# A change to a kernel

A Trainium2 kernel in raw Bass. Each change is traced through the code before it is run; then its result is given, and at the end why.

## The inputs

From the reference program:

~~~python
D_MODEL = 1024
BATCH = 1
SEQ = 256
DEPTH = 2
GRID_W = 64
CTX_LEN = 256
EPS = 1e-6
N_MOD = 6
CONV_W = 4
RG_HEADS = 6
RG_HEAD_DIM = 128
RG_WIDTH = RG_HEADS * RG_HEAD_DIM
RG_C = 8.0
FN_GROUPS = 4
FN_GROUP_DIM = 64
FN_WIDTH = FN_GROUPS * FN_GROUP_DIM
EVEN_IN = 2 * RG_WIDTH + FN_WIDTH
EVEN_MIX = RG_WIDTH + FN_WIDTH
ML_HEADS = 4
ML_HEAD_DIM = 128
ML_WIDTH = ML_HEADS * ML_HEAD_DIM
ML_CHUNK = 128
ML_N_GATES = 2 * 2 * ML_HEADS
ML_COLS = 4 * ML_WIDTH + ML_N_GATES
MLA_HEADS = 8
MLA_NOPE = 64
MLA_ROPE = 32
MLA_V = 64
MLA_Q_LORA = 384
MLA_KV_LORA = 256
MLA_WIDTH = MLA_HEADS * MLA_V
MLA_COLS = MLA_Q_LORA + MLA_KV_LORA + MLA_ROPE
ODD_IN = ML_COLS + MLA_COLS
ODD_MIX = ML_WIDTH + MLA_WIDTH
ATTN_BLOCK = 128
ROPE_THETA = 10000.0
PEER_HEADS = 8
PEER_KEY_DIM = 256
PEER_N_KEYS = 128
PEER_N_EXPERTS = PEER_N_KEYS * PEER_N_KEYS
PEER_TOPK = 16
PEER_BLOCK = 128
N_EVEN = (DEPTH + 1) // 2
N_ODD = DEPTH // 2
kernel_name = "hybrid_rglru_fnet_mlstm_mla_peer_dit"
~~~

The reference program's inputs, by name, type and shape:

~~~text
x: float32 [1, 256, 1024]
c: float32 [1, 1024]
ctx: float32 [1, 256, 1024]
c_ctx: float32 [1024]
mod_w: float32 [2, 1024, 6144]
mod_b: float32 [2, 6144]
norm_mix_g: float32 [2, 1024]
norm_ffn_g: float32 [2, 1024]
ev_w_in: float32 [1, 1024, 1792]
ev_w_out: float32 [1, 1024, 1024]
rg_conv_w: float32 [1, 4, 768]
rg_conv_b: float32 [1, 768]
rg_wa: float32 [1, 2, 6, 128, 128]
rg_ba: float32 [1, 2, 768]
rg_wx: float32 [1, 2, 6, 128, 128]
rg_bx: float32 [1, 2, 768]
rg_lam: float32 [1, 2, 768]
fn_w: float32 [1, 4, 64, 64]
fn_b: float32 [1, 256]
od_w_in: float32 [1, 1024, 2736]
od_w_out: float32 [1, 1024, 1024]
ml_conv_w: float32 [1, 4, 1024]
ml_conv_b: float32 [1, 1024]
ml_gate_b: float32 [1, 16]
ml_head_g: float32 [1, 512]
mla_q_norm_g: float32 [1, 384]
mla_w_uq: float32 [1, 384, 768]
mla_kv_norm_g: float32 [1, 256]
mla_w_ukv: float32 [1, 256, 1024]
peer_w_q: float32 [2, 1024, 2048]
peer_keys: float32 [2, 2, 8, 128, 128]
peer_u: float32 [2, 16384, 1024]
peer_v: float32 [2, 16384, 1024]
final_g: float32 [1024]
~~~

## The kernel

This version passes the check below. Parts that the changes do not touch are left out, as marked.

~~~python
import math
from contextlib import ExitStack
import concourse.bass as bass
import numpy as np
from concourse import mybir
ALU = mybir.AluOpType
ACT = mybir.ActivationFunctionType
F32 = mybir.dt.float32
I32 = mybir.dt.int32
U32 = mybir.dt.uint32
AX = mybir.AxisListType.X
P = 128
D = 1024
KT = D // P
SEG = 256
T = 2 * SEG
# ... lines 17 to 19 left out
RG_H = 6
EV_J = 14
ML_H = 4
# ... lines 23 to 26 left out
PH = 8
NK = 128
TOPK = 16
SLOTS = PH * TOPK
PIECE_J = 4
PIECES = 2 * N_MOD * KT // PIECE_J
MOD_RING = 3
U_RING, V_RING = 8, 4
LAG = 20
NEG = -3.0e38
GATE_ROWS = 100
HALF_ROWS = 36
# ... lines 39 to 51 left out
CONSTS, N_CONSTS = offsets([
    ("ident", P), ("chan_dft", 2, P), ("time_dft", 2, 2, SEG), ("rope_cos", SEG),
    ("rope_sin", SEG), ("rope_swap", QD), ("causal", 2, 2, SEG), ("pick", 2 * ML_H, P),
    ("iota", TOPK)])
EVEN, N_EVEN = offsets([("rg_w", 2, 2, RG_H, P), ("fn_w", 2, 64)])
# ... lines 57 to 73 left out
class Norm:
    def __init__(self, name, sem, src, squares, bank, work, out, tokens, blocks, eps_of=None):
        self.src, self.squares, self.bank, self.work, self.out = src, squares, bank, work, out
# ... lines 77 to 83 left out
    def act_squares(self, act):
        for d in range(self.blocks):
            if d >= 2:
                act.wait_ge(self.summed, d - 1)
            act.activation(self.squares[:, d % 2, 0:self.tokens], self.src(d),
# ... lines 89 to 94 left out
    def dve_mean(self, dve):
        dve.wait_ge(self.summed, self.blocks)
        dve.tensor_scalar(self.work, self.bank, 1.0 / (self.blocks * P), EPS, ALU.mult,
                          ALU.add).then_inc(self.mean, 1)
# ... lines 99 to 101 left out
    def dve_scale(self, dve, steps):
        dve.wait_ge(self.root, 1)
        steps(dve.reciprocal(self.work, self.work))
        for d in range(self.blocks):
            dve.tensor_tensor(self.out(d), self.src(d), self.work, ALU.mult).then_inc(self.scaled, 1)
    def act_affine(self, act, parts, scale, shift):
        for d in range(self.blocks):
            act.wait_ge(self.scaled, d + 1)
            for n, part in enumerate(parts):
# ... lines 111 to 113 left out
                else:
                    last = act.activation(at, at, ACT.Identity, scale=scale(d, n), bias=shift(d, n))
            last.then_inc(self.ready, 1)
def softplus_tail(dve, steps, e, z, z2, p):
    steps(dve.tensor_scalar(z, e, 2.0, None, ALU.add))
    steps(dve.reciprocal(z, z))
# ... lines 120 to 122 left out
    for k in (15, 13, 11, 9, 7, 5, 3):
        steps(dve.scalar_tensor_tensor(out=p, in0=p, scalar=1.0 / k, in1=z2, op0=ALU.add, op1=ALU.mult))
    steps(dve.scalar_tensor_tensor(out=p, in0=p, scalar=1.0, in1=z, op0=ALU.add, op1=ALU.mult))
    steps(dve.tensor_scalar(p, p, 2.0, None, ALU.mult))
def backbone(nc, hT0, cols_in, consts_in, mod_w, ev_in, ev_out, even_in, od, w_uq,
             w_uk, w_uv, od_out, peer_q, peer_keys, peer_u, peer_v, out):
    with ExitStack() as ctx:
# ... lines 130 to 151 left out
        def const(name):
            return field(consts, CONSTS, name)
        ident = const("ident")
# ... lines 155 to 173 left out
        mod_ring, _ = view(early, 0, MOD_RING, KT, PIECE_J * P)
        at = 0
        xpad, at = view(early, at, RG_H, 2, SEG + CONV_W - 1)
        h_fwd, _ = view(early, 0, RG_H, T)
# ... lines 178 to 199 left out
        with nc.Block() as block:
            @block.sync
            def _(sp_eng):
# ... lines 203 to 219 left out
            def _(act):
# ... lines 221 to 223 left out
            def _(dve):
# ... lines 225 to 227 left out
                steps(dve.scalar_tensor_tensor(out=silu[:], in0=silu[:], scalar=1.0, in1=col("cond"),
                                               op0=ALU.add, op1=ALU.mult))
# ... lines 230 to 232 left out
                steps(dve.tensor_tensor(
                    m, mod_ps.rearrange("p (a s) -> p a s", s=2),
                    col("mod_b").rearrange("p l a -> p (l a)").unsqueeze(2).to_broadcast([P, 2 * N_MOD * KT, 2]),
                    ALU.add))
                for l in range(2):
                    for half in range(2):
                        last = dve.scalar_tensor_tensor(
                            out=gain[:, l, half], in0=modc[:, l, 3 * half + 1], scalar=1.0,
                            in1=col("norm_g")[:, l, half].unsqueeze(2).to_broadcast([P, KT, 2]),
                            op0=ALU.add, op1=ALU.mult)
                        last.then_inc(mod_ready, 1)
            @block.tensor
            def _(pe):
# ... lines 246 to 278 left out
        with nc.Block() as block:
            @block.scalar
            def _(act):
# ... lines 282 to 287 left out
                act.activation(sp[:, 1], sp[:, 1], ACT.Exp, scale=-1.0).then_inc(lam_exp, 1)
                act.wait_ge(pads_set, 1)
                for j in range(EV_J):
# ... lines 291 to 295 left out
                    elif j < 2 * RG_H:
# ... lines 297 to 301 left out
                def gates(d):
                    for n in range(2 * RG_H):
# ... lines 304 to 307 left out
                        if kind == 0:
                            act.activation(decay_t[:, h], bank, ACT.Tanh, scale=0.5,
                                           bias=half_b[:, 0, i:i + 1]).then_inc(gate_taken, 1)
                            act.wait_ge(gate_taken, 2 * RG_H * d + n + 1)
                            steps(act.activation(decay_t[:, h], decay_t[:, h], ACT.Tanh,
                                                 scale=sp[:, 7, i:i + 1], bias=sp[:, 7, i:i + 1]))
                        else:
                            act.activation(drive[:, h], bank, ACT.Tanh, scale=0.5,
                                           bias=half_b[:, 1, i:i + 1]).then_inc(gate_taken, 1)
# ... lines 317 to 322 left out
                for n in range(4):
                    j, s = n // 2, n % 2
                    act.wait_ge(fourier_product, 10 + n)
                    act.activation(mixT[:, RG_H + j, segs[s]], ps[:, 5 + n % 2, 0:SEG], ACT.Identity,
                                   bias=col("fn_b")[:, j:j + 1]).then_inc(y_four_ready, 1)
# ... lines 328 to 330 left out
            def _(dve):
# ... lines 332 to 346 left out
                steps(dve.tensor_tensor(sp[:, 4], sp[:, 4], sp[:, 0], ALU.add))
# ... lines 348 to 350 left out
                for h in range(RG_H):
                    dve.wait_ge(taken, h + 1)
                    at = xc[:, h].rearrange("p (s t) -> p s t", s=2)
                    steps(dve.tensor_scalar(at, xpad[:, h, :, 0:SEG], w[:, h, 0:1],
                                            col("rg_conv_b")[:, h:h + 1], ALU.mult, ALU.add))
                    for i in range(1, CONV_W):
                        last = dve.scalar_tensor_tensor(out=at, in0=xpad[:, h, :, i:i + SEG],
                                                        scalar=w[:, h, i:i + 1], in1=at, op0=ALU.mult,
                                                        op1=ALU.add)
# ... lines 360 to 367 left out
                def direction(d):
                    xc_all, out_h = xc[:], (h_fwd if d == 0 else root_t)
                    dve.wait_ge(gate_taken, 2 * RG_H * (d + 1))
                    steps(dve.scalar_tensor_tensor(out=drive, in0=drive, scalar=1.0, in1=xc_all,
                                                   op0=ALU.add, op1=ALU.mult))
                    dve.wait_ge(roots, d + 1)
                    steps(dve.tensor_scalar(decay, decay_t, 1.0, None, ALU.add))
                    steps(dve.reciprocal(decay, decay))
                    steps(dve.tensor_tensor(drive, drive, root_t, ALU.mult))
                    steps(dve.tensor_tensor(drive, drive, decay, ALU.mult))
                    steps(dve.tensor_scalar(decay, decay, 2.0, -1.0, ALU.mult, ALU.add))
                    for h in range(RG_H):
                        if d == 0:
                            steps(dve.tensor_tensor_scan(out=out_h[:, h], data0=decay[:, h],
                                                         data1=drive[:, h], initial=0.0,
                                                         op0=ALU.mult, op1=ALU.add))
                        else:
                            for s, first in ((0, 0.0), (1, out_h[:, h, 0:1])):
                                steps(dve.tensor_tensor_scan(
                                    out=out_h[:, h, segs[s]][:, ::-1], data0=decay[:, h, segs[s]][:, ::-1],
                                    data1=drive[:, h, segs[s]][:, ::-1], initial=first,
                                    op0=ALU.mult, op1=ALU.add))
# ... lines 390 to 392 left out
                for h in range(RG_H):
                    steps(dve.tensor_tensor(root_t[:, h], root_t[:, h], h_fwd[:, h], ALU.add))
                    dve.tensor_tensor(mixT[:, h], root_t[:, h], gate[:, h], ALU.mult).then_inc(mix_ready, 1)
                for n in range(KT):
                    dve.wait_ge(even_out, n + 1)
                    for s in range(2):
                        last = dve.scalar_tensor_tensor(
                            out=hT[:, n, segs[s]], in0=ps[:, BANK[n % 4], segs[s]],
                            scalar=modc[:, 0, 2, n, s:s + 1], in1=hT[:, n, segs[s]], op0=ALU.mult,
                            op1=ALU.add)
                    last.then_inc(even_added, 1)
            @block.tensor
            def _(pe):
# ... lines 406 to 418 left out
                for j in range(2):
                    for m in range(2):
                        last = pe.matmul(ps[:, 5, (2 * j + m) * 64:(2 * j + m) * 64 + 64],
                                         const("chan_dft")[:, m], field(even_w, EVEN, "fn_w")[:, j],
# ... lines 423 to 444 left out
                for n in range(4):
# ... lines 446 to 448 left out
                    for tl in range(2):
                        for m in range(2):
                            last = pe.matmul(ps[:, 5 + n % 2, 0:SEG], xw[:, 2 * s + tl, j, m * P:(m + 1) * P],
                                             const("time_dft")[:, m, tl], start=(tl + m == 0),
# ... lines 453 to 463 left out
                        last = pe.matmul(ps[:, BANK[n % 4], :], w_out[:, k, n * P:(n + 1) * P], mixT[:, k],
                                         start=(k == 0), stop=(k == KT - 1))
                    last.then_inc(even_out, 1)
        even_stack.close()
        end_phase()
        def peer(layer, first_token, tiles):
            name = f"peer{layer}"
            stack = ExitStack()
            def psb(what, shape, dt=F32):
                return stack.enter_context(nc.sbuf_tensor(f"{name}_{what}", shape, dt))
            def psem(what):
                return sem(f"{name}_{what}")
            segments = segs if first_token == 0 else [slice(0, SEG)]
            seg_of = 0 if first_token == 0 else 1
            n_tokens = tiles * P
            w_q = psb("w_q", [P, 4, KT, 4 * P])
            keys = psb("keys", [P, PH, 2, NK])
            u_rows = psb("u_rows", [P, U_RING, D])
            v_rows = psb("v_rows", [P, V_RING, D])
            diag = psb("diag", [P, TOPK, P])
            xs = psb("xs", [P, KT, P])
            q_sb = psb("q", [P, 2, P])
            scores = psb("scores", [P, PH, 2, NK])
            vals = psb("vals", [P, 2, TOPK])
            ids = psb("ids", [P, 2, TOPK], U32)
            ids_f = psb("ids_f", [P, 2, TOPK])
            sums = psb("sums", [P, TOPK, TOPK])
            top = psb("top", [P, TOPK])
            pos = psb("pos", [P, TOPK], U32)
            pair = psb("pair", [P, 2, TOPK], U32)
            pair_f = psb("pair_f", [P, 2, TOPK])
# ... lines 495 to 503 stand in the diff
            w_q_loaded = [psem(f"w_q_loaded{c}") for c in range(4)]
            keys_loaded = psem("keys_loaded")
            u_landed = [psem(f"u_landed{r}") for r in range(U_RING)]
            v_landed = [psem(f"v_landed{r}") for r in range(V_RING)]
            turn = psem("turn")
            pause = psem("pause")
            own = psem("choice_steps")
            dve_steps = psem("dve_steps")
            staged = psem("staged")
            q_product, q_taken = psem("q_product"), psem("q_taken")
            s_product, s_taken = psem("s_product"), psem("s_taken")
            scores_used = psem("scores_used")
            soft_in, soft_out = psem("soft_in"), psem("soft_out")
            expert_ready = psem("expert_ready")
            dots_done = psem("dots_done")
            gelu_in, gelu_out = psem("gelu_in"), psem("gelu_out")
            weight_ready = psem("weight_ready")
            diag_ready = psem("diag_ready")
            v_added = psem("v_added")
            f_ready = psem("f_ready")
            sum_taken = psem("sum_taken")
            y_turned = psem("y_turned")
            y_added = psem("y_added")
            f_tok = ps[:, 0:2, :].rearrange("p a b -> p (a b)")
            acc = ps[:, 2:4, :]
            q_ps, s_ps = ps[:, 4, 0:2 * P], ps[:, 5, 0:2 * NK]
            norm = Norm(f"{name}_norm", sem, lambda d: hT[:, d, first_token:first_token + n_tokens],
                        squares, ps[:, 6, 0:n_tokens], rms[:, 0:n_tokens],
                        lambda d: uT[:, d, first_token:first_token + n_tokens], n_tokens, KT)
            def tokens_of(t):
                return bass.ds(t * P + first_token, P)
            with nc.Block() as block:
                @block.sync
                def _(sp_eng):
# ... lines 538 to 542 left out
                def _(pool):
                    def gather_u(t, s):
                        if s % TOPK == 0:
                            pool.wait_ge(expert_ready, t * PH + (s // TOPK + 1))
                            pool.sem_inc(turn, 1)
                        pool.wait_ge(dots_done, t * SLOTS + (s + 1))
                        pool.sem_inc(turn, 1)
                        pool.indirect_dma_start(
                            out=u_rows[:, s % U_RING, :], out_offset=None, in_=peer_u[layer],
                            in_offset=bass.IndirectOffsetOnAxis(
                                ap=expert[:, s // TOPK, s % TOPK:s % TOPK + 1], axis=0)
                        ).then_inc(u_landed[s % U_RING], 16)
                    def gather_v(t, s):
                        pool.wait_ge(v_added, t * SLOTS + (s + 1 + SLOTS - V_RING))
                        pool.sem_inc(turn, 1)
                        pool.indirect_dma_start(
                            out=v_rows[:, s % V_RING, :], out_offset=None, in_=peer_v[layer],
                            in_offset=bass.IndirectOffsetOnAxis(
                                ap=expert[:, s // TOPK, s % TOPK:s % TOPK + 1], axis=0)
                        ).then_inc(v_landed[s % V_RING], 16)
                    def tile(t, more):
                        for s in range(SLOTS):
                            if s + LAG < SLOTS:
                                gather_u(t, s + LAG)
                            elif more:
                                gather_u(t + 1, s + LAG - SLOTS)
                            gather_v(t, s)
                    for s in range(LAG):
                        gather_u(0, s)
                    with pool.Fori(0, tiles - 1) as t:
                        tile(t, True)
                    tile(tiles - 1, False)
                @block.scalar
                def _(act):
                    norm.act_squares(act)
                    norm.act_root(act)
                    norm.act_affine(act, segments,
                                    lambda d, s: gain[:, layer, 1, d, s + seg_of:s + seg_of + 1],
                                    lambda d, s: modc[:, layer, 3, d, s + seg_of:s + seg_of + 1])
                    def stage(t):
                        act.activation(xs[:], uT[:, :, tokens_of(t)], ACT.Copy).then_inc(staged, 1)
                    def take_q(n):
                        act.wait_ge(q_product, n + 1)
                        act.activation(q_sb[:].rearrange("p a b -> p (a b)"), q_ps, ACT.Copy).then_inc(q_taken, 1)
                    def take_scores(n, h):
# ... lines 588 to 600 stand in the diff
                            act.wait_ge(gelu_in, t * PH + (j + 1))
                            act.activation(gelu_t[:, 1], gelu_t[:, 0], ACT.Tanh, scale=GELU_S).then_inc(gelu_out, 1)
                            for k in range(TOPK):
# ... lines 604 to 615 stand in the diff
                        act.wait_ge(v_added, t * SLOTS + 2 * SLOTS)
                        at = uT[:, :, tokens_of(t)]
                        for half in range(2):
                            last = act.activation(at[:, 4 * half:4 * half + 4, :],
                                                  acc[:, half].rearrange("p (a b) -> p a b", a=4), ACT.Copy)
# ... lines 621 to 631 stand in the diff
                @block.vector
                def _(dve):
                    steps = Steps(dve, dve_steps)
                    dve.sem_inc(dots_done, U_RING)
# ... lines 636 to 677 stand in the diff
                                dve.wait_ge(f_ready, t + 1)
                            for k in range(TOPK):
                                s = j * TOPK + k
                                r = s % U_RING
# ... lines 682 to 701 stand in the diff
                    dve.sem_clear(own)
                    tile(Steps(dve, own), tiles - 1, False)
                    for t in range(tiles):
                        for d in range(KT):
                            dve.wait_ge(y_turned, t * 2 + d // 4 + 1)
                            at = hT[:, d, first_token + t * P:first_token + (t + 1) * P]
                            side = seg_of + t // 2
                            last = dve.scalar_tensor_tensor(
                                out=at, in0=ps[:, 4 + (2 * t + d // 4) % 4, d % 4 * P:d % 4 * P + P],
                                scalar=modc[:, layer, 5, d, side:side + 1], in1=at, op0=ALU.mult,
                                op1=ALU.add)
                            if d % 4 == 3:
                                last.then_inc(y_added, 1)
                @block.tensor
                def _(pe):
                    pe.sem_inc(v_added, SLOTS)
                    pe.sem_inc(sum_taken, 1)
                    norm.pe_sums(pe, ones[:])
                    def query(n, h, free):
                        if free is not None:
                            pe.wait_ge(q_taken, free)
                        for half in range(2):
                            hp = 2 * h + half
                            for k in range(KT):
                                last = pe.matmul(q_ps[:, half * P:half * P + P],
                                                 w_q[:, hp // 4, k, hp % 4 * P:hp % 4 * P + P], xs[:, k],
                                                 start=(k == 0), stop=(k == KT - 1))
                        last.then_inc(q_product, 1)
                    def score(n, h, free):
                        pe.wait_ge(q_taken, n + 1)
                        if free is not None:
                            pe.wait_ge(s_taken, free)
                        for half in range(2):
                            last = pe.matmul(s_ps[:, half * NK:half * NK + NK], q_sb[:, half], keys[:, h, half],
                                             start=True, stop=True)
                        last.then_inc(s_product, 1)
                    def by_token(t):
                        for d in range(KT):
                            last = pe.transpose(f_tok[:, d * P:(d + 1) * P], xs[:, d], ident)
                        last.then_inc(f_ready, 1)
                    def tile(t, more):
                        for j in range(PH):
                            for k in range(TOPK):
                                s = j * TOPK + k
                                r = s % V_RING
                                if s == 0:
                                    pe.wait_ge(sum_taken, t + 1)
                                pe.wait_ge(v_landed[r], t * (16 * SLOTS // V_RING) + 16 * (s // V_RING + 1))
                                pe.wait_ge(diag_ready, t * SLOTS + (s + 1))
                                for half in range(2):
# ... lines 752 to 770 stand in the diff
                    for c in (2, 3):
                        pe.wait_ge(w_q_loaded[c], 16)
                    with pe.Fori(0, tiles - 1) as t:
                        tile(t, True)
                    tile(tiles - 1, False)
                    pe.wait_ge(sum_taken, tiles + 1)
                    for n in range(2 * tiles):
                        if n >= 4:
                            pe.wait_ge(y_added, n - 3)
                        t = n // 2
                        for i in range(4):
                            last = pe.transpose(
                                ps[:, 4 + n % 4, i * P:i * P + P],
                                uT[:, n % 2 * 4 + i, first_token + t * P:first_token + (t + 1) * P], ident)
                        last.then_inc(y_turned, 1)
                    pe.wait_ge(y_added, 2 * tiles)
            stack.close()
            end_phase()
        peer(0, 0, T // P)
        odd_stack = ExitStack()
        def osb(name, shape):
            return odd_stack.enter_context(nc.sbuf_tensor(name, shape, F32))
        N_LAT = SEG
        width = dict(ODD_PARTS)
        part_at, at = {}, 0
        for part, n in ODD_PARTS:
            part_at[part] = at
            at += KT * n
        od_w = osb("od_w", [P, at])
        uq_w = osb("uq_w", [P, Q_LORA // P, MLA_H * QD])
        uk_w = osb("uk_w", [P, KV_LORA // P, MLA_H, NOPE])
# ... lines 802 to 842 left out
        part_loaded = {part: sem(f"od_{part}_loaded") for part, _ in ODD_PARTS}
# ... lines 844 to 883 left out
        with nc.Block() as block:
            @block.sync
            def _(sp_eng):
# ... lines 887 to 896 left out
            def _(pool):
# ... lines 898 to 904 left out
            def _(act):
# ... lines 906 to 912 left out
                for n, (part, i) in enumerate(UNITS):
                    act.wait_ge(unit_out, n + 1)
                    bank = ps[:, BANK[n % 4], :]
                    if part == "gates":
                        act.activation(g_in[0:HALF_ROWS], bank[0:HALF_ROWS], ACT.Identity,
                                       bias=gate_b[0:HALF_ROWS])
                        last = act.activation(g_forget[0:HALF_ROWS], bank[64:GATE_ROWS], ACT.Identity,
                                              bias=gate_b[64:GATE_ROWS])
                    elif part == "k":
                        last = act.activation(k_pad[:, i, :, 2:2 + SEG],
                                              bank.rearrange("p (s t) -> p s t", s=2), ACT.Copy)
                    elif part == "q":
                        last = act.activation(q_pad[:, i, 2:2 + SEG], bank[:, 0:N_LAT], ACT.Copy)
                    elif part == "ckv":
                        last = act.activation(ckv[:, i], bank, ACT.Copy)
                    elif part == "krope":
                        last = act.activation(k_rot[0:QD], bank[0:QD], ACT.Copy)
                    elif part == "cq":
                        last = act.activation(cq[:, i], bank[:, 0:N_LAT], ACT.Copy)
                    elif part == "v":
# ... lines 933 to 938 left out
                act.activation(at, at, ACT.Exp, scale=-1.0).then_inc(forget_exp, 1)
                for n in range(2 * ML_H):
# ... lines 941 to 944 left out
                    src = ks_ml[:, n] if n < ML_H else qs_ml[:, n - ML_H]
                    act.activation(th[:, n % 2, 0:size], src, ACT.Tanh, scale=0.5).then_inc(conv_tanh, 1)
                act.wait_ge(stab_in, 1)
                at = chain_b[0:HALF_ROWS, 7, N_LAT:T]
                act.activation(at, at, ACT.Exp).then_inc(stab_ready, 1)
                kv_norm.act_squares(act)
                kv_norm.act_root(act)
                kv_norm.act_affine(act, [slice(0, T)], lambda d, _: col("kv_norm_g")[:, d:d + 1], None)
# ... lines 953 to 955 left out
                q_norm.act_affine(act, [slice(0, N_LAT)], lambda d, _: col("q_norm_g")[:, d:d + 1], None)
# ... lines 957 to 959 left out
                def ml_e(m):
                    act.wait_ge(ml_arg, m + 1)
                    at = weights_ml[:, m % 2]
                    act.activation(at, at, ACT.Exp).then_inc(ml_exp, 1)
# ... lines 964 to 989 left out
                for h in range(MLA_H):
                    for qt in range(2):
# ... lines 992 to 995 left out
                        act.activation(probs[:, qt], ps[:, 3 + qt, :], ACT.Exp, scale=ATT_SCALE,
                                       bias=soft_a[:, qt, 1:2], accum_out=soft_a[:, qt, 2:3]).then_inc(att_exp, 1)
# ... lines 998 to 1011 left out
            def _(dve):
# ... lines 1013 to 1027 left out
                for n in range(2 * ML_H):
# ... lines 1029 to 1031 left out
                    if n < ML_H:
                        to = ks_ml[:, i].rearrange("p (s t) -> p s t", s=2)
                        src = lambda a: k4[:, i, :, a:a + SEG]
                    else:
                        to = qs_ml[:, i]
                        src = lambda a: q4[:, i, a:a + SEG]
                    steps(dve.tensor_scalar(to, src(0), w[:, blk, 0:1], col("ml_conv_b")[:, blk:blk + 1],
                                            ALU.mult, ALU.add))
                    for a in range(1, CONV_W):
                        last = dve.scalar_tensor_tensor(out=to, in0=src(a), scalar=w[:, blk, a:a + 1],
                                                        in1=to, op0=ALU.mult, op1=ALU.add)
# ... lines 1043 to 1051 left out
                steps(dve.tensor_tensor_scan(out=run, data0=e, data1=lf, initial=0.0, op0=ALU.mult,
                                             op1=ALU.add))
                B = chain_b[:, 4]
                for s, first in ((0, 0.0), (1, B[back, 0:1])):
                    steps(dve.tensor_tensor_scan(
                        out=B[back, segs[s]][:, ::-1], data0=chain_b[back, 0, segs[s]][:, ::-1],
                        data1=chain_b[back, 3, segs[s]][:, ::-1], initial=first, op0=ALU.mult, op1=ALU.add))
                dve.tensor_tensor(c, gi, run, ALU.subtract).then_inc(c_ready, 1)
                dve.wait_ge(c_ready, 1)
                steps(dve.tensor_tensor_scan(out=m_run, data0=c, data1=c, initial=NEG, op0=ALU.max,
                                             op1=ALU.max))
                M, C = chain_b[:, 6], chain_b[:, 5]
                for s, first in ((0, NEG), (1, M[back, 0:1])):
# ... lines 1065 to 1070 left out
                for n in range(2 * ML_H):
# ... lines 1072 to 1074 left out
                    dve.scalar_tensor_tensor(out=at, in0=th[:, n % 2, 0:size], scalar=1.0, in1=at,
                                             op0=ALU.add, op1=ALU.mult).then_inc(qk_ready, 1)
# ... lines 1077 to 1080 left out
                steps(dve.tensor_tensor(q_sin[0:QD, 0], ps[0:QD, 6, 0:N_LAT], const("rope_sin")[0:QD], ALU.mult))
                steps(dve.tensor_tensor(k_rot[0:QD, LAT], k_rot[0:QD, LAT], const("rope_cos")[0:QD], ALU.mult))
                dve.tensor_tensor(k_rot[0:QD, LAT], k_rot[0:QD, LAT], q_sin[0:QD, 0],
                                  ALU.add).then_inc(key_ready, 1)
# ... lines 1085 to 1090 left out
                def ml_d(m):
# ... lines 1092 to 1095 left out
                    for kt in range(T // P):
                        row = 32 * d + h
                        last = dve.tensor_scalar(weights_ml[:, m % 2, kt], ps[:, 1 + m % 2, 0:N_LAT],
                                                 c_col[:, kt, row:row + 1], 0.0, ALU.add, ALU.min)
                    last.then_inc(ml_arg, 1)
                def ml_p(m):
# ... lines 1102 to 1109 left out
                    dve.tensor_tensor(late, late, const("causal")[:, d], ALU.mult).then_inc(ml_weights, 1)
                def ml_h(m):
# ... lines 1112 to 1114 left out
                    steps(dve.reciprocal(h_rec, h_rec))
# ... lines 1116 to 1118 left out
                    else:
                        steps(dve.tensor_tensor(to, ps[:, 3 + m % 2, 0:N_LAT], h_rec, ALU.mult))
                        dve.tensor_tensor(h_sum[:, h], h_sum[:, h], h_rec, ALU.add).then_inc(ml_head, 1)
# ... lines 1122 to 1131 left out
                for i in range(2):
                    dve.tensor_scalar(weights_ml[:, i, 0:2].rearrange("p a b -> p (a b)"),
                                      ps[:, 5 if i == 0 else 0, :], 4.0 / P, 4.0 * EPS, ALU.mult,
                                      ALU.add).then_inc(out_ms, 1)
                dve.wait_ge(out_root, 2)
                for i in range(2):
                    at = weights_ml[:, i, 0:2]
                    steps(dve.reciprocal(at, at))
                    for j in range(2):
# ... lines 1141 to 1144 left out
                        dve.scalar_tensor_tensor(out=mix2[:, h], in0=o_tanh[:, h], scalar=1.0,
                                                 in1=h_sum[:, h], op0=ALU.add,
                                                 op1=ALU.mult).then_inc(ml_mixed, 1)
                def rotate(h):
# ... lines 1149 to 1152 left out
                    steps(dve.tensor_tensor(q_sin[0:QD, b], ps[0:QD, 0, 0:N_LAT], const("rope_sin")[0:QD], ALU.mult))
                    steps(dve.tensor_tensor(q_att[0:QD, b], q_raw[0:QD, b], const("rope_cos")[0:QD], ALU.mult))
                    dve.tensor_tensor(q_att[0:QD, b], q_att[0:QD, b], q_sin[0:QD, b], ALU.add).then_inc(q_ready, 1)
                    dve.wait_ge(q_ready, h + 1)
                rotate(0)
                for h in range(MLA_H):
                    for qt in range(2):
                        n = 2 * h + qt
                        dve.wait_ge(att_scores, n + 1)
                        steps(dve.reduce_max(soft_a[:, qt, 0:1], ps[:, 3 + qt, :], AX))
# ... lines 1163 to 1166 left out
                    for qt in range(2):
                        n = 2 * h + qt
                        dve.wait_ge(att_exp, n + 1)
                        steps(dve.reciprocal(soft_a[:, qt, 3:4], soft_a[:, qt, 2:3]))
                        dve.tensor_scalar(probs[:, qt], probs[:, qt], soft_a[:, qt, 3:4], None,
                                          ALU.mult).then_inc(att_probs, 1)
                for n in range(KT):
                    dve.wait_ge(odd_out, n + 1)
                    dve.scalar_tensor_tensor(
                        out=hT[:, n, LAT], in0=ps[:, BANK[n % 4], 0:N_LAT],
                        scalar=modc[:, 1, 2, n, 1:2], in1=hT[:, n, LAT], op0=ALU.mult,
                        op1=ALU.add).then_inc(odd_added, 1)
            @block.tensor
            def _(pe):
# ... lines 1181 to 1202 left out
                pe.matmul(ps[0:QD, 6, 0:N_LAT], const("rope_swap")[0:QD], k_rot[0:QD, LAT], start=True,
# ... lines 1204 to 1219 left out
                def spread(m):
# ... lines 1221 to 1223 left out
                    pe.matmul(ps[:, 1 + m % 2, :], const("pick")[0:HALF_ROWS, i], chain_b[0:HALF_ROWS, 7],
# ... lines 1225 to 1272 left out
                def swap_q(h):
# ... lines 1274 to 1276 left out
                    pe.matmul(ps[0:QD, 0, 0:N_LAT], const("rope_swap")[0:QD], q_raw[0:QD, h % 2],
# ... lines 1278 to 1328 left out
        with nc.Block() as block:
            @block.scalar
            def _(act):
                last_norm.act_squares(act)
                last_norm.act_root(act)
                last_norm.act_affine(act, [slice(0, N_LAT)], lambda d, _: col("final_g")[:, d:d + 1], None)
            @block.vector
            def _(dve):
# ... lines 1337 to 1340 left out
            def _(pe):
                last_norm.pe_sums(pe, ones[:])
            @block.sync
            def _(sp_eng):
# ... lines 1345 to 1353 left out
def constants():
# ... lines 1355 to 1388 left out
    put("iota", np.broadcast_to(np.arange(TOPK), (P, TOPK)))
    return c
def lay_out(x, c, ctx, c_ctx, mod_w, mod_b, norm_mix_g, norm_ffn_g, ev_w_in, ev_w_out, rg_conv_w,
# ... lines 1392 to 1422 left out
    at, _ = EVEN["fn_w"]
# ... lines 1424 to 1443 left out
    od = np.concatenate([rows_of(parts[name]).reshape(P, -1) for name, _ in ODD_PARTS], 1)
# ... lines 1445 to 1483 left out
~~~

## The check

Each version is built for the chip and then run in the instruction-level simulator with its race detector on. The run must end, and the outputs must be finite and agree with the reference within bounds. A version can fail by a data race, a semaphore race, a deadlock, NaN or inf, wrong values, a read of memory that it has not written, or a refusal by the build. The simulator fills memory that was never written with NaN and refuses most reads of bytes that still belong to an earlier tile.

## Change 1, to the kernel above

~~~diff
--- before.py
+++ after.py
@@ -495,9 +495,9 @@
             hot = psb("hot", [P, 2, TOPK, TOPK])
             picked = psb("picked", [P, 2, TOPK])
             expert = psb("expert", [P, PH, TOPK], I32)
-            soft = psb("soft", [P, TOPK + 4])
-            g_half = psb("g_half", [P, PH, TOPK])
-            dot = psb("dot", [P, TOPK])
+            soft = psb("soft", [P, 2, TOPK + 4])
+            g_half = psb("g_half", [P, TOPK])
+            dot = psb("dot", [P, 2, TOPK])
             gelu_t = psb("gelu_t", [P, 2, TOPK])
             xg = psb("xg", [P, TOPK])
             weight = psb("weight", [P, PH, TOPK])
@@ -588,13 +588,13 @@
                         act.wait_ge(scores_used, n + 1)
                         act.wait_ge(s_product, n + 1)
                         act.activation(scores[:, h].rearrange("p a b -> p (a b)"), s_ps, ACT.Copy).then_inc(s_taken, 1)
-                    def soften(n):
+                    def soften(n, i):
                         act.wait_ge(soft_in, n + 1)
-                        act.activation(soft[:, 0:TOPK], top[:], ACT.Exp, bias=soft[:, TOPK:TOPK + 1],
-                                       accum_out=soft[:, TOPK + 1:TOPK + 2]).then_inc(soft_out, 1)
+                        act.activation(soft[:, i, 0:TOPK], top[:], ACT.Exp, bias=soft[:, i, TOPK:TOPK + 1],
+                                       accum_out=soft[:, i, TOPK + 1:TOPK + 2]).then_inc(soft_out, 1)
                     def tile(t, more):
                         for j in range(PH):
-                            if j == 5 and more:
+                            if j == 4 and more:
                                 act.wait_ge(q_product, t * PH + PH)
                                 act.wait_ge(f_ready, t + 1)
                                 stage(t + 1)
@@ -604,12 +604,12 @@
                                 s = j * TOPK + k
                                 if k == 0:
                                     act.wait_ge(weight_ready, t * PH + (j + 1))
-                                if k == 3 and (j < 5 or more):
-                                    take_q(t * PH + (j + 3))
-                                if k == 4 and (j < 6 or more):
-                                    soften(t * PH + (j + 2))
-                                if k == 6 and (j < 5 or more):
-                                    take_scores(t * PH + (j + 3), (j + 3) % PH)
+                                if k == 3 and (j < 4 or more):
+                                    take_q(t * PH + (j + 4))
+                                if k == 0 and (j < 6 or more):
+                                    soften(t * PH + (j + 2), j % 2)
+                                if k == 6 and (j < 4 or more):
+                                    take_scores(t * PH + (j + 4), (j + 4) % PH)
                                 act.wait_ge(v_added, t * SLOTS + (s + 1 + SLOTS - TOPK))
                                 act.activation(diag[:, k], ident, ACT.Copy,
                                                scale=weight[:, j, k:k + 1]).then_inc(diag_ready, 1)
@@ -621,11 +621,11 @@
                         last.then_inc(sum_taken, 1)
                     act.wait_ge(norm.ready, KT)
                     stage(0)
-                    for n in range(3):
+                    for n in range(4):
                         take_q(n)
                         take_scores(n, n)
-                        if n > 0:
-                            soften(n - 1)
+                        if n in (1, 2):
+                            soften(n - 1, n - 1)
                     with act.Fori(0, tiles - 1) as t:
                         tile(t, True)
                     tile(tiles - 1, False)
@@ -636,42 +636,70 @@
                     dve.sem_inc(scores_used, PH)
                     norm.dve_mean(dve)
                     norm.dve_scale(dve, steps)
-                    def top16(chain, src, values, indices):
-                        chain(dve.max(values[:, 0:8], src))
-                        chain(dve.max_index(indices[:, 0:8], values[:, 0:8], src))
-                        chain(dve.match_replace(src, values[:, 0:8], src, NEG))
-                        chain(dve.max(values[:, 8:16], src))
-                        return dve.max_index(indices[:, 8:16], values[:, 8:16], src)
-                    def choose(chain, n, h):
-                        dve.wait_ge(s_taken, n + 1)
-                        dve.wait_ge(v_added, n * TOPK + (TOPK + SLOTS - SLOTS))
-                        dve.sem_inc(pause, 1)
-                        chain(top16(chain, scores[:, h, 0], vals[:, 0], ids[:, 0]))
-                        top16(chain, scores[:, h, 1], vals[:, 1], ids[:, 1]).then_inc(scores_used, 1)
-                        dve.wait_ge(scores_used, n + (PH + 1))
-                        chain(dve.tensor_tensor(
-                            sums[:], vals[:, 0].unsqueeze(2).to_broadcast([P, TOPK, TOPK]),
-                            vals[:, 1].unsqueeze(1).to_broadcast([P, TOPK, TOPK]), ALU.add))
-                        chain(top16(chain, sums[:].rearrange("p a b -> p (a b)"), top[:], pos[:]))
-                        dve.tensor_scalar(soft[:, TOPK:TOPK + 1], top[:, 0:1], -1.0, None,
-                                          ALU.mult).then_inc(soft_in, 1)
-                        chain(dve.tensor_single_scalar(pair[:, 0], pos[:], 4, ALU.logical_shift_right))
-                        chain(dve.tensor_single_scalar(pair[:, 1], pos[:], TOPK - 1, ALU.bitwise_and))
-                        chain(dve.tensor_copy(pair_f[:], pair[:]))
-                        chain(dve.tensor_copy(ids_f[:], ids[:]))
+                    def choice(chain, k, n, h, behind=True):
+                        halves = [(scores[:, h, i], vals[:, i], ids[:, i]) for i in range(2)]
+                        grid = sums[:].rearrange("p a b -> p (a b)")
                         full = [P, 2, TOPK, TOPK]
-                        chain(dve.tensor_tensor(
-                            hot[:], pair_f[:].unsqueeze(3).to_broadcast(full),
-                            const("iota").unsqueeze(1).unsqueeze(1).to_broadcast(full), ALU.is_equal))
-                        chain(dve.tensor_tensor(hot[:], hot[:], ids_f[:].unsqueeze(2).to_broadcast(full), ALU.mult))
-                        chain(dve.tensor_reduce(picked[:], hot[:], AX, ALU.add))
-                        dve.scalar_tensor_tensor(out=expert[:, h], in0=picked[:, 0], scalar=float(NK),
-                                                 in1=picked[:, 1], op0=ALU.mult,
-                                                 op1=ALU.add).then_inc(expert_ready, 1)
-                        dve.wait_ge(soft_out, n + 1)
-                        chain(dve.reciprocal(soft[:, TOPK + 2:TOPK + 3], soft[:, TOPK + 1:TOPK + 2]))
-                        chain(dve.tensor_scalar(g_half[:, h], soft[:, 0:TOPK], soft[:, TOPK + 2:TOPK + 3],
-                                                0.5, ALU.mult, ALU.mult))
+                        if k == 0:
+                            dve.wait_ge(s_taken, n + 1)
+                            dve.wait_ge(v_added, n * TOPK + TOPK)
+                            dve.sem_inc(pause, 1)
+                            for src, values, _ in halves:
+                                chain(dve.max(values[:, 0:8], src))
+                        elif k == 1:
+                            for src, values, places in halves:
+                                chain(dve.max_index(places[:, 0:8], values[:, 0:8], src))
+                        elif k == 2:
+                            for src, values, _ in halves:
+                                chain(dve.match_replace(src, values[:, 0:8], src, NEG))
+                        elif k == 3:
+                            for src, values, _ in halves:
+                                chain(dve.max(values[:, 8:16], src))
+                        elif k == 4:
+                            chain(dve.max_index(ids[:, 0, 8:16], vals[:, 0, 8:16], scores[:, h, 0]))
+                            dve.max_index(ids[:, 1, 8:16], vals[:, 1, 8:16],
+                                          scores[:, h, 1]).then_inc(scores_used, 1)
+                        elif k == 5:
+                            dve.wait_ge(scores_used, n + (PH + 1))
+                            if behind:
+                                dve.wait_ge(soft_out, n)
+                            chain(dve.tensor_tensor(
+                                sums[:], vals[:, 0].unsqueeze(2).to_broadcast([P, TOPK, TOPK]),
+                                vals[:, 1].unsqueeze(1).to_broadcast([P, TOPK, TOPK]), ALU.add))
+                        elif k == 6:
+                            chain(dve.max(top[:, 0:8], grid))
+                        elif k == 7:
+                            chain(dve.max_index(pos[:, 0:8], top[:, 0:8], grid))
+                            chain(dve.tensor_scalar(soft[:, h % 2, TOPK:TOPK + 1], top[:, 0:1], -1.0,
+                                                    None, ALU.mult))
+                        elif k == 8:
+                            chain(dve.match_replace(grid, top[:, 0:8], grid, NEG))
+                        elif k == 9:
+                            chain(dve.max(top[:, 8:16], grid))
+                        elif k == 10:
+                            dve.tensor_copy(ids_f[:], ids[:]).then_inc(soft_in, 1)
+                            chain(dve.max_index(pos[:, 8:16], top[:, 8:16], grid))
+                        elif k == 11:
+                            chain(dve.tensor_single_scalar(pair[:, 0], pos[:], 4, ALU.logical_shift_right))
+                            chain(dve.tensor_single_scalar(pair[:, 1], pos[:], TOPK - 1, ALU.bitwise_and))
+                        elif k == 12:
+                            chain(dve.tensor_copy(pair_f[:], pair[:]))
+                        elif k == 13:
+                            chain(dve.tensor_tensor(
+                                hot[:], pair_f[:].unsqueeze(3).to_broadcast(full),
+                                const("iota").unsqueeze(1).unsqueeze(1).to_broadcast(full), ALU.is_equal))
+                        elif k == 14:
+                            dve.wait_ge(soft_in, n + 1)
+                            chain(dve.tensor_tensor(hot[:], hot[:], ids_f[:].unsqueeze(2).to_broadcast(full), ALU.mult))
+                        else:
+                            chain(dve.tensor_reduce(picked[:], hot[:], AX, ALU.add))
+                            dve.scalar_tensor_tensor(out=expert[:, h], in0=picked[:, 0], scalar=float(NK),
+                                                     in1=picked[:, 1], op0=ALU.mult,
+                                                     op1=ALU.add).then_inc(expert_ready, 1)
+                    def weigh(t, j):
+                        dve.wait_ge(gelu_out, t * PH + (j + 1))
+                        dve.scalar_tensor_tensor(out=weight[:, j], in0=gelu_t[:, 1], scalar=1.0, in1=xg[:],
+                                                 op0=ALU.add, op1=ALU.mult).then_inc(weight_ready, 1)
                     def tile(chain, t, more):
                         for j in range(PH):
                             if j == 0:
@@ -682,20 +710,32 @@
                                 dve.wait_ge(u_landed[r], t * (16 * SLOTS // U_RING) + 16 * (s // U_RING + 1))
                                 dve.tensor_tensor_reduce(
                                     out=u_rows[:, r], in0=u_rows[:, r], in1=f_tok, scale=1.0, scalar=0.0,
-                                    op0=ALU.mult, op1=ALU.add, accum_out=dot[:, k:k + 1]).then_inc(dots_done, 1)
+                                    op0=ALU.mult, op1=ALU.add,
+                                    accum_out=dot[:, j % 2, k:k + 1]).then_inc(dots_done, 1)
+                                if k == 1 and j > 0:
+                                    weigh(t, j - 1)
+                                if k == 12:
+                                    dve.wait_ge(soft_out, t * PH + (j + 1))
+                                    chain(dve.reciprocal(soft[:, j % 2, TOPK + 2:TOPK + 3],
+                                                         soft[:, j % 2, TOPK + 1:TOPK + 2]))
+                                if k == 13:
+                                    chain(dve.tensor_scalar(g_half[:], soft[:, j % 2, 0:TOPK],
+                                                            soft[:, j % 2, TOPK + 2:TOPK + 3], 0.5,
+                                                            ALU.mult, ALU.mult))
+                                if j < 6 or more:
+                                    choice(chain, k, t * PH + (j + 2), (j + 2) % PH)
                             dve.wait_ge(dots_done, t * SLOTS + ((j + 1) * TOPK + U_RING))
-                            chain(dve.tensor_tensor(gelu_t[:, 0], dot[:], dot[:], ALU.mult))
+                            d = dot[:, j % 2]
+                            chain(dve.tensor_tensor(gelu_t[:, 0], d, d, ALU.mult))
                             chain(dve.tensor_scalar(gelu_t[:, 0], gelu_t[:, 0], GELU_C, 1.0, ALU.mult, ALU.add))
-                            dve.tensor_tensor(gelu_t[:, 0], gelu_t[:, 0], dot[:], ALU.mult).then_inc(gelu_in, 1)
-                            chain(dve.tensor_tensor(xg[:], dot[:], g_half[:, j], ALU.mult))
-                            dve.wait_ge(gelu_out, t * PH + (j + 1))
-                            dve.scalar_tensor_tensor(out=weight[:, j], in0=gelu_t[:, 1], scalar=1.0, in1=xg[:],
-                                                     op0=ALU.add, op1=ALU.mult).then_inc(weight_ready, 1)
-                            if j < 6 or more:
-                                choose(chain, t * PH + (j + 2), (j + 2) % PH)
+                            dve.tensor_tensor(gelu_t[:, 0], gelu_t[:, 0], d, ALU.mult).then_inc(gelu_in, 1)
+                            chain(dve.tensor_tensor(xg[:], d, g_half[:], ALU.mult))
+                            if j == PH - 1:
+                                weigh(t, j)
                     chain = Steps(dve, own)
                     for n in range(2):
-                        choose(chain, n, n)
+                        for k in range(TOPK):
+                            choice(chain, k, n, n, behind=n > 0)
                     with dve.Fori(0, tiles - 1) as t:
                         dve.sem_clear(own)
                         tile(Steps(dve, own), t, True)
@@ -752,19 +792,19 @@
                                     last = pe.matmul(acc[:, half], diag[:, k], v_rows[:, r, half * 512:half * 512 + 512],
                                                      start=(s == 0), stop=(s == SLOTS - 1))
                                 last.then_inc(v_added, 1)
-                                if k == 2 and (j < 5 or more):
+                                if k == 2 and (j < 4 or more):
                                     if j == 5:
                                         pe.wait_ge(staged, t + 2)
-                                    query(t * PH + (j + 3), (j + 3) % PH, t * PH + (j + 3))
-                                if k == 5 and (j < 5 or more):
-                                    score(t * PH + (j + 3), (j + 3) % PH, t * PH + (j + 3))
+                                    query(t * PH + (j + 4), (j + 4) % PH, t * PH + (j + 4))
+                                if k == 5 and (j < 4 or more):
+                                    score(t * PH + (j + 4), (j + 4) % PH, t * PH + (j + 4))
                             if j == 6 and more:
                                 pe.wait_ge(dots_done, t * SLOTS + (SLOTS + U_RING))
                                 by_token(t + 1)
                     pe.wait_ge(staged, 1)
                     pe.wait_ge(keys_loaded, 16)
                     by_token(0)
-                    for n in range(3):
+                    for n in range(4):
                         pe.wait_ge(w_q_loaded[n // 2], 16)
                         query(n, n, n if n else None)
                         score(n, n, n if n else None)
~~~

### Trace

1. Hunks in order.
 - Buffers: `soft` becomes [P,2,20], `dot` [P,2,16], `g_half` [P,16].
 - ACT: `soften(n, i)` picks a slot and moves from k=4 to k=0; `stage(t+1)` moves from j=5 to j=4; `take_q` and `take_scores` run 4 ahead; the preamble covers 4 heads.
 - DVE: `choose` becomes 16 pieces `choice(k)`, one after each dot; `weigh(j-1)` runs at k=1 of block j; the softmax finish runs at k=12 and 13. `soft_in` now rides on the `ids_f` copy.
 - PE: `query` and `score` run 4 ahead, with `if j == 5: pe.wait_ge(staged, t + 2)` unchanged.

2. Space and operands. Per partition `soft` grows 80 bytes, `dot` grows 64 and `g_half` shrinks 448, so the total falls. Every new operand is an SBUF slice of a type used before; pointer scalars such as `soft[:, j % 2, TOPK + 2:TOPK + 3]` are [P,1]. `h % 2` is a Python number, because h is `(j + 2) % PH`.

3. Does PE read `xs` before it is staged? At j=4, k=2 the call is `query(t*8+8, 0, ...)`, the next tile's first, and the `staged` wait stands only at j=5. Its `free` wait, q_taken >= 8(t+1), is met by take_q(t*8+7) at ACT j=3, before `stage(t+1)`, so that wait orders nothing. Just above, though, PE executed `pe.wait_ge(diag_ready, t*SLOTS + (s + 1))` with s=66, so 128t+67. ACT issues diag 66 in block j=4, after `stage(t+1)` at the head of that block. ScalarE is strict FIFO by the Trainium skill's TensorE page, and engine-attached increments fire on completion; the kernel's own `last.then_inc(sum_taken, 1)` after two copies rests on the same in-order completion. Diag 64 to 66 therefore come after the stage, and `diag_ready` carries the missing order.

4. Does `stage` overwrite `xs` under a reader? It waits q_product >= 8t+8. Query 8t+7 is issued at PE j=3, k=2. It also waits f_ready >= t+1, the earlier `by_token(t)`. `by_token(t+1)` reads at the end of PE j=6, and the next stage waits f_ready t+2. All readers are covered.

5. Query and score counts. The preamble gives 4, a looping tile 8, the last tile 4 (j<4), total 8·tiles on both PE and ACT. Preamble n=3 uses hp=6,7, chunk 1, and waits w_q_loaded[1]. `score(n)` waits q_taken n+1, posted at ACT k=3 before PE k=5; take_scores at k=6 follows PE's score at k=5. `q_sb` is rewritten by take_q(n) after q_product n+1, which follows score(n-1) in PE program order. Banks 4 and 5 keep their q_taken and s_taken guards.

6. `scores` slots. take_scores(n) waits scores_used >= n+1, which starts at 8: n=8 needs 9, meaning choice 0 finished its k=4. Choice n at DVE block j=n-2 waits s_taken n+1, supplied at ACT block j-2, k=6. That position needs weigh(j-2), issued at DVE block j-1, k=1. For j=0 and 1 of the first tile the preamble supplied n=2 and 3.

7. Can the delayed `weigh` deadlock the gathers? For weigh(3) at block 4, k=1, DVE needs u of s=65, gathered by Pool after gather_v(44). That one waits V products through 40, in block 2, and weigh(2) ran in block 3. gather_u(64) needs expert n=4, made in block 2. ACT's gelu 3 comes after its block 2 diags, the last of which needs V through 31. No cycle appears.

8. Tile boundary. weigh(7) runs after DVE block 7 and needs ACT past block 6: diag 111 needs V through 95. `by_token(t+1)` needs dots through 127, whose rows Pool gathered at iteration 107. ACT closes the tile after V 127; gather_v(127) follows gather_u(t+1,19), which needs 12 dots of the new tile. Those need f_ready, already posted after PE block 6. Within those 12 trips DVE waits s_taken for n=8t+10 (ACT block 6) and soft_out for soften(8t+9) (ACT block 7, k=0, after weigh(7)). Expert 8t+9, needed by gather_u(t+1,16), is written in DVE block 7, k=15. The chain moves.

9. Soft waits. At k=5 of block j, n=j+2 requires soften(j+1). ACT does that in block j-1, k=0, after weight_ready j, posted by weigh(j-1) at k=1 of this same DVE block, four trips earlier. Its soft_in came at k=10 of block j-1. In the preamble choice 1 waits soft_out 1, and soften(0) follows take_scores(1); choice 0 has no wait to make. At k=12 soften(j) is already covered.

10. `soft` slots. soften(j+2) writes slot j%2 after weight_ready j+1, posted in DVE block j+1, behind the k=13 read of that slot. Choice j+2 writes column 16 of that slot at k=7, while soften(j)'s bias read is covered by the k=5 wait. `top` is rewritten at k=6 after that same wait, so soften(n-1) has read it. `soft_in` posts on a copy issued after the chained k=9 max, so both halves of `top` and the bias are complete.

11. Other DVE hazards. `ids`: the last max_index posts scores_used, waited at k=5 before the copy. `ids_f`: waited by soft_in at k=14. `picked` is chained before the expert write. `expert[:, h]` is rewritten at k=15, after the k=0 wait v_added >= 16n+16: at j=6, 128t+144, sixteen V products of the current tile, so gathers of the old indices have landed. `gelu_t`, `xg` and `g_half` are rewritten only at the next block, behind weigh(j). The dot column is covered by the dots_done wait at the block end.

12. `own` clearing. Before each `sem_clear` the last chained operation is the `xg` product, or the preamble reduction. The definition of `Steps` is left out; its printed use before dependent reads requires an immediate wait. About 22 chained steps per choice is no more than before.

13. Arithmetic. The top-16 sequence, index split, softmax and gelu keep their operands; `weigh` uses the same `gelu_t` and `xg`.

14. Weighing. No race, cycle or changed value was found. The riskiest access is the j=4 query reading `xs`, closed by `pe.wait_ge(diag_ready, t * SLOTS + (s + 1))`. The forecast is that the version passes.

Verdict before the run: it passes the check (chance of passing: 85 in 100).

### Result

The version passed the check.

## Why change 1 passed

A near version deadlocked:

~~~text
DeadlockException: Deadlock detected!
simulate(): machine quiescent with 13 timeline(s) still parked — deadlock:
  Core 0: ACT waits for DVE, DVE waits for ACT.
  The program has branches, so an instruction said to be still to come may never run.
  Core 0: ACT is stuck at I-4291 (RegisterAlu, just before kernel.py:593): peer0_weight_ready (Sem133) is 0 and must be >= 1. DVE I-5522 (TensorScalarPtr, kernel.py:701) would add 1, but comes 7 instructions after I-17143, where DVE is stuck; 15 more instructions would add to it.
[cut]
~~~

From that version to this one (the hunks that bear on the fault; one other is left out):

~~~diff
--- before.py
+++ after.py
@@ -605,10 +605,10 @@
                                 if k == 0:
                                     act.wait_ge(weight_ready, t * PH + (j + 1))
-                                if k == 3 and (j < 5 or more):
-                                    take_q(t * PH + (j + 3))
+                                if k == 3 and (j < 4 or more):
+                                    take_q(t * PH + (j + 4))
                                 if k == 0 and (j < 6 or more):
                                     soften(t * PH + (j + 2), j % 2)
-                                if k == 6 and (j < 5 or more):
-                                    take_scores(t * PH + (j + 3), (j + 3) % PH)
+                                if k == 6 and (j < 4 or more):
+                                    take_scores(t * PH + (j + 4), (j + 4) % PH)
                                 act.wait_ge(v_added, t * SLOTS + (s + 1 + SLOTS - TOPK))
                                 act.activation(diag[:, k], ident, ACT.Copy,
@@ -622,8 +622,8 @@
                     act.wait_ge(norm.ready, KT)
                     stage(0)
-                    for n in range(3):
+                    for n in range(4):
                         take_q(n)
                         take_scores(n, n)
-                        if n > 0:
+                        if n in (1, 2):
                             soften(n - 1, n - 1)
                     with act.Fori(0, tiles - 1) as t:
@@ -793,10 +793,10 @@
                                                      start=(s == 0), stop=(s == SLOTS - 1))
                                 last.then_inc(v_added, 1)
-                                if k == 2 and (j < 5 or more):
+                                if k == 2 and (j < 4 or more):
                                     if j == 5:
                                         pe.wait_ge(staged, t + 2)
-                                    query(t * PH + (j + 3), (j + 3) % PH, t * PH + (j + 3))
-                                if k == 5 and (j < 5 or more):
-                                    score(t * PH + (j + 3), (j + 3) % PH, t * PH + (j + 3))
+                                    query(t * PH + (j + 4), (j + 4) % PH, t * PH + (j + 4))
+                                if k == 5 and (j < 4 or more):
+                                    score(t * PH + (j + 4), (j + 4) % PH, t * PH + (j + 4))
                             if j == 6 and more:
                                 pe.wait_ge(dots_done, t * SLOTS + (SLOTS + U_RING))
@@ -805,5 +805,5 @@
                     pe.wait_ge(keys_loaded, 16)
                     by_token(0)
-                    for n in range(3):
+                    for n in range(4):
                         pe.wait_ge(w_q_loaded[n // 2], 16)
                         query(n, n, n if n else None)
~~~

The tightest spot is the new DVE order. In block j, for j > 0, `choice` at k=0 runs `dve.wait_ge(s_taken, n + 1)` with n=j+2, one trip before `weigh(t, j - 1)` at k=1. ACT block j-1 cannot pass its k=0 `act.wait_ge(weight_ready, t * PH + (j + 1))` until that `weigh` has run. So scores j+2 must be taken no later than ACT block j-2. `take_scores(t * PH + (j + 4), (j + 4) % PH)` does this, with four heads taken in the preamble. This ordering rule comes from the code.

The near version led by three. Its preamble supplied heads 0 to 2, so DVE block 1, k=0 needs head 3 (`s_taken` 4). That came from ACT block 0, k=6, behind `weight_ready` 1, which `weigh(t, 0)` posts only at DVE block 1, k=1.

The message agrees: ACT is stuck on `peer0_weight_ready`, 0 where >= 1 is needed, and DVE is stuck at I-17143, 7 instructions before I-5522. The cut hides DVE's wait. Just before that `weigh`, the only waits of DVE on ACT are `s_taken` at k=0 and `gelu_out`, and ACT runs the Tanh that posts `gelu_out` before its `weight_ready` wait, so the unmet one is `s_taken`.

The longer lead also moves the next tile's first query to PE j=4, outside `if j == 5`. `pe.wait_ge(diag_ready, t * SLOTS + (s + 1))` keeps it after the staging copy.

On a chip. No chip run of this version is shown, and a pass in the simulator leaves that open.

The trace in hindsight. The forecast was right. Step 6 decided it: scores come from ACT block j-2, which needs only `weigh(j-2)` from DVE block j-1. Step 3 closed the query at j=4: s=66, `diag_ready` 128t+67.

Step 10 is false in one case: "weight_ready j+1, posted in DVE block j+1". For j=7, `if j == PH - 1` posts it at the end of block 7, as step 8 says. That is still behind the k=13 read, so the slot stays safe. The same exception touches step 6 at j=1 and step 9 at j=0 of a later tile: the `weigh` they place at k=1 is then `weigh(7)`, posted at the end of block 7, which is earlier and so harmless. Step 9's last sentence needs another ground at j=7 of the last tile: no `choice` runs there, and soften(7) is already covered by the `gelu_out` wait of `weigh(t, 6)` at k=1, since ACT issues the Tanh that posts it after that soften.

Step 12 rested on the left-out definition of `Steps`. The pass settles, for the simulator, its doubt about `sem_clear(own)` and the cycle question of steps 7 to 9.

To carry over. When a consumer's work is spread between the producer's steps and a post is delayed to a later trip, recount the lookahead: each wait placed ahead of the delayed post must be met by work that does not itself wait for that post.
